# A change to a kernel

A Trainium2 kernel in Tile for eight cores. Each change is traced through the code before it is run; then its result is given, and at the end why.

## The inputs

From the reference program:

~~~python
D_MODEL = 1024
BATCH = 1
SEQ = 512
DEPTH = 1
CHUNK = 64
N_META = 16
META_PAD = CHUNK - N_META
Q_BLOCK = 128
FOX_HEADS = 8
FOX_HEAD_DIM = 64
FOX_WIDTH = FOX_HEADS * FOX_HEAD_DIM
GDN_HEADS = 8
GDN_HEAD_DIM = 64
GDN_WIDTH = GDN_HEADS * GDN_HEAD_DIM
GDN_CONV = 4
D_FF = 2816
FFN_CONV = 3
IN_SPLITS = (3 * FOX_WIDTH, FOX_HEADS, 3 * GDN_WIDTH, GDN_WIDTH, GDN_HEADS, GDN_HEADS, 2 * D_MODEL)
IN_WIDTH = 3 * FOX_WIDTH + FOX_HEADS + 4 * GDN_WIDTH + 2 * GDN_HEADS + 2 * D_MODEL
RMS_EPS = 1e-6
NEG_INF = -1e30
kernel_name = "hybrid_fox_gdn_convffn_meta"
_first_inputs = setup_float32
_narrow_inputs = setup_float32
~~~

The reference program's inputs, by name, type and shape, before any split over the cores:

~~~text
x: bfloat16 [1, 512, 1024]
meta_tokens: bfloat16 [16, 1024]
w_in: bfloat16 [1, 1024, 5656]
fgt_bias: bfloat16 [1, 8]
gdn_conv_w: bfloat16 [1, 4, 1536]
gdn_a_log: bfloat16 [1, 8]
gdn_dt_bias: bfloat16 [1, 8]
gdn_norm_w: bfloat16 [1, 64]
gate_bias: bfloat16 [1, 2048]
w_branch_fox: bfloat16 [1, 512, 1024]
w_branch_gdn: bfloat16 [1, 512, 1024]
w_out: bfloat16 [1, 1024, 1024]
norm_mix_w: bfloat16 [1, 1024]
norm_ffn_w: bfloat16 [1, 1024]
ffn_w_up: bfloat16 [1, 1024, 5632]
ffn_conv_w: bfloat16 [1, 3, 5632]
ffn_conv_b: bfloat16 [1, 5632]
ffn_w_down: bfloat16 [1, 2816, 1024]
norm_final_w: bfloat16 [1024]
~~~

## The kernel

This version passes the check below. Parts that the changes do not touch are left out, as marked.

~~~python
import numpy as np
import ml_dtypes
from concourse import mybir
import concourse.bass as bass
BF = mybir.dt.bfloat16
F = mybir.dt.float32
AF = mybir.ActivationFunctionType
OP = mybir.AluOpType
GROUPS = [list(range(8))]
EPS = 1e-6
NEG = -1e30
P = 106
NB = 5
T = P * NB
HALF = [(0, 3), (3, 2)]
KA = 6
LEVELS = (2, 4, 8, 16, 32, 64)
def input_shard_spec():
    return {}
def _consts():
    i = np.arange(128)
    p, f = i[:, None], i[None, :]
# ... lines 23 to 39 left out
def kernel(tc, ins, outs, dbg=None):
    nc = tc.nc
    out = outs[0]
    V, S, G, PE, SP = nc.vector, nc.scalar, nc.gpsimd, nc.tensor, nc.sync
# ... lines 44 to 48 left out
    with tc.sbuf_pool(name="sb", bufs=1) as sb, tc.sbuf_pool(name="wk", bufs=2) as wk, \
            tc.psum_pool(name="pp", bufs=6) as pp, tc.psum_pool(name="pq", bufs=1) as pq:
        def ps(shape, dt=F, name="ps"):
            return pp.tile(shape, dt, tag="ps", name=name)
        def mm(o, l, r, start=True, stop=True):
            PE.matmul(o, l, r, start=start, stop=stop, skip_group_check=True)
        x = ins["x"][0]
        meta = ins["meta_tokens"]
        w_in = ins["w_in"][0]
        identb_t = sb.tile([128, 128], BF, name="identb")
        cb = sb.tile([128, cb_np.shape[1]], BF, name="cb")
        cfb = sb.tile([128, 384], BF, name="cfb")
        identf_t = sb.tile([128, 128], F, name="identf")
        cf = sb.tile([128, 384], F, name="cf")
        S.dma_start(out=identb_t[:], in_=ci_d[:, :])
        junkA = sb.tile([128, 1024], BF, name="junkA")
        wz = sb.tile([128, 128], BF, name="wz")
        V.memset(wz[:], 0.0)
        xt = [sb.tile([P, 1024], BF, name=f"xt{b}") for b in range(NB)]
# ... lines 68 to 73 left out
        prowm = sb.tile([8, 128], BF, name="prowm")
        S.dma_start(out=prowm[:], in_=ins["norm_mix_w"][0].rearrange("(k p) -> k p", p=128))
        prow = sb.tile([32, 192], BF, name="prow")
        V.memset(prow[:], 0.0)
        def wload(name, cols):
            n = sum(c[1] for c in cols)
            t = sb.tile([128, 8, n], BF, name=name)
            o = 0
            for off, c in cols:
                SP.dma_start(out=t[:, :, o:o + c], in_=w_in[:, bass.ds(off, c)].rearrange("(k p) c -> p k c", p=128))
                o += c
            return t
        w_gqk = wload("w_gqk", [(pid * 64 + 1544, 64), (pid * 64 + 1544 + 512, 64)])
        w_nat = wload("w_nat", [(pid + 3592, 1), (pid + 3600, 1), (pid + 1536, 1), (pid * 64 + 3080, 64), (pid * 64 + 1024, 64)])
        hs = sb.tile([128, 4], BF, name="hs")
# ... lines 89 to 97 left out
        nw = sb.tile([128, 64], BF, name="nw")
        SP.dma_start(out=nw[:], in_=ins["gdn_norm_w"][0:1, :].partition_broadcast(128))
        xown = sb.tile([66, 1024], BF, name="xown")
        for hf in range(2):
# ... lines 102 to 105 left out
        w_gate = [[sb.tile([128, 4, 1024], BF, name=f"w_gate{i}{kh}", tag=f"big{2 * i + kh}") for kh in range(2)] for i in range(2)]
# ... lines 107 to 109 left out
        w_br = []
        for nm in ("w_branch_fox", "w_branch_gdn"):
            t = sb.tile([128, 4, 1024], BF, name=nm)
            SP.dma_start(out=t[:], in_=ins[nm][0].rearrange("(p e) c -> p e c", e=4))
            w_br.append(t)
        w_o = [sb.tile([128, 4, 1024], BF, name=f"w_o{kh}") for kh in range(2)]
        for k in range(0, 8, 2):
            SP.dma_start(out=w_o[k // 4][:, k % 4:k % 4 + 2], in_=ins["w_out"][0][k * 128:(k + 2) * 128].rearrange("(k p) c -> p k c", p=128))
        w_up = [sb.tile([128, 8, 352], BF, name=f"w_up{g}") for g in range(2)]
# ... lines 119 to 121 left out
        KR = [128, 128, 96]
        prow2 = sb.tile([24, 128], BF, name="prow2")
# ... lines 124 to 130 left out
        w_dn = sb.tile([128, 3, 1024], BF, name="w_dn")
        SP.dma_start(out=w_dn[:, 0:2], in_=ins["ffn_w_down"][0][bass.ds(pid * 352, 256), :].rearrange("(k p) c -> p k c", p=128))
        SP.dma_start(out=w_dn[0:96, 2], in_=ins["ffn_w_down"][0][bass.ds(pid * 352 + 256, 96), :])
        wfb = sb.tile([128, 256], BF, name="wfb")
# ... lines 135 to 137 left out
        identb = identb_t[:]
# ... lines 139 to 142 left out
        esel = cb[0:64, 1152:1600]
# ... lines 144 to 148 left out
        onesf = sb.tile([128, 128], F, name="onesf")
        V.memset(onesf[:], 1.0)
        onesb = sb.tile([128, 1], BF, name="onesb")
        V.memset(onesb[:], 1.0)
        nhalf = sb.tile([128, 8], F, name="nhalf")
        V.memset(nhalf[:], -0.5)
        phalf = sb.tile([128, 8], F, name="phalf")
        V.memset(phalf[:], 0.5)
        cst = sb.tile([128, 4], F, name="cst")
        V.memset(cst[:, 1:2], 1.0)
        junkV = sb.tile([128, 1024], BF, name="junkV")
        hTa = [sb.tile([128, KA, n * P], BF, name=f"hTa{h}") for h, (b0, n) in enumerate(HALF)]
        hTb = [sb.tile([128, 8 - KA, n * P], BF, name=f"hTb{h}") for h, (b0, n) in enumerate(HALF)]
        def hTk(h, k):
            return hTa[h][:, k] if k < KA else hTb[h][:, k - KA]
        ss = [sb.tile([P, n], F, name=f"ss{h}") for h, (b0, n) in enumerate(HALF)]
        rstd = [sb.tile([P, n], F, name=f"rstd{h}") for h, (b0, n) in enumerate(HALF)]
        rbc = [sb.tile([128, n * P], F, name=f"rbc{h}") for h, (b0, n) in enumerate(HALF)]
        mixw_t = sb.tile([128, 8], F, name="mixw")
        mixw = mixw_t[:]
        def mixload():
            ptm = ps([128, 8], BF, "ptm")
            PE.transpose(ptm[:], prowm[:], identb[0:8, 0:8])
            V.tensor_copy(mixw_t[:], ptm[:])
        def blk(h, j):
            b = HALF[h][0] + j
            p = ps([128, KA, P], BF, "xT")
            p2 = ps([128, 8 - KA, P], BF, "xT2")
            for k in range(8):
                PE.transpose(p[:, k] if k < KA else p2[:, k - KA], xt[b][:, k * 128:(k + 1) * 128], identb[0:P, 0:P])
            V.tensor_tensor(hTa[h][:, :, j * P:(j + 1) * P], p[:, 0:KA], mixw[:, 0:KA].unsqueeze(2).to_broadcast([128, KA, P]), OP.mult)
            for k in range(KA, 8):
                S.activation(hTb[h][:, k - KA, j * P:(j + 1) * P], p2[:, k - KA], AF.Copy, scale=mixw[:, k:k + 1])
        def sqs(h, j):
            b = HALF[h][0] + j
            acc = ss[h][:, j:j + 1]
            if b % 2 == 0:
                S.activation(junkA[0:P, :], xt[b][:], AF.Square, accum_out=acc)
            else:
                V.tensor_tensor_reduce(junkV[0:P, :], xt[b][:], xt[b][:], 1.0, 0.0, OP.mult, OP.add, acc)
        def stat(h):
            n = HALF[h][1]
            V.tensor_scalar(ss[h][:], ss[h][:], 1.0 / 1024, EPS, OP.mult, OP.add)
            G.tensor_tensor(rstd[h][:], ss[h][:], nhalf[0:P, 0:n], OP.pow)
        def rbcs(h):
            n = HALF[h][1]
            pr = ps([128, n * P], F, "pr")
            for j in range(n):
                mm(pr[:, j * P:(j + 1) * P], rstd[h][:, j:j + 1].to_broadcast([P, 128]), identf[0:P, 0:P])
            S.copy(rbc[h][:], pr[:])
        def proj(w, h, M, lo=0):
            n = HALF[h][1] * P
            p = ps([128, n], F, "proj")
            for k in range(8):
                mm(p[lo:lo + M], w[:, k, :], hTk(h, k), start=k == 0, stop=k == 7)
            return p
        uqk = [sb.tile([128, 3 + n * P], BF, name=f"uqk{h}") for h, (b0, n) in enumerate(HALF)]
        uvq = [sb.tile([128, 3 + n * P], BF, name=f"uvq{h}") for h, (b0, n) in enumerate(HALF)]
        V.memset(uqk[0][:, 0:3], 0.0)
        V.memset(uvq[0][:, 0:3], 0.0)
        def evac(u, h, p):
            n = HALF[h][1] * P
            V.tensor_tensor(u[h][:, 3:3 + n], p[:], rbc[h][:], OP.mult)
            if h == 0:
                V.tensor_copy(u[1][:, 0:3], u[0][:, 3 * P:3 * P + 3])
        nall = sb.tile([P, NB, 131], F, name="nall")
        znat = nall[:, :, 3:67]
        vnat = sb.tile([P, NB, 64], BF, name="vnat")
        fba = nall
        def nat(h):
            b0, n = HALF[h]
            for j in range(n):
                b = b0 + j
                p = ps([P, 131], F, "nat")
                for k in range(8):
                    mm(p[:], hTk(h, k)[:, j * P:(j + 1) * P], w_nat[:, k, :], start=k == 0, stop=k == 7)
                V.tensor_scalar(nall[:, b], p[:], rstd[h][:, j:j + 1], None, OP.mult)
        hsf = sb.tile([128, 4], F, name="hsf")
        y = sb.tile([P, NB, 2], F, name="y")
        e1 = sb.tile([P, NB, 2], F, name="e1")
        A_ = sb.tile([128, 1], F, name="A_")
        beta = sb.tile([P, NB], F, name="beta")
        sp = sb.tile([P, NB, 2], F, name="sp")
        g = sb.tile([P, NB], F, name="g")
        spf = sb.tile([P, NB], F, name="spf")
        def soft():
            V.tensor_scalar(y[:, :, 0], fba[:, :, 2], hsf[0:P, 0:1], -1.0, OP.add, OP.mult)
            V.tensor_scalar(y[:, :, 1], fba[:, :, 1], hsf[0:P, 2:3], None, OP.add)
            S.activation(e1[:], y[:], AF.Abs)
            S.activation(e1[:], e1[:], AF.Exp, scale=-1.0)
            S.activation(A_[:], hsf[:, 3:4], AF.Exp)
            S.activation(beta[:], fba[:, :, 0], AF.Tanh, scale=0.5)
            S.activation(e1[:], e1[:], AF.Ln, bias=cst[0:P, 1:2])
        def soft1():
            V.scalar_tensor_tensor(sp[:], y[:], 0.0, e1[:], OP.max, OP.add)
            V.tensor_scalar(g[:], sp[:, :, 1], A_[0:P], -1.0, OP.mult, OP.mult)
            for h, (b0, n) in enumerate(HALF):
                V.tensor_tensor(gl_[h][:], stril[0:P, 0:P].unsqueeze(1).to_broadcast([P, n, P]),
                                g[:, b0:b0 + n].unsqueeze(2).to_broadcast([P, n, P]), OP.mult)
            G.tensor_scalar(beta[:], beta[:], 0.5, 0.5, OP.mult, OP.add)
            G.tensor_copy(spf[:], sp[:, :, 0])
        pgs = []
        def decay_mm():
            pg = ps([P, 2, NB], F, "pg")
            mm(pg[:, 0], triu[0:P, 0:P], g[:])
            mm(pg[:, 1], onesf[0:P, 0:P], g[:])
            pgs.append(pg)
        ge = sb.tile([P, 3, NB], F, name="ge")
        e = sb.tile([P, 3, NB], F, name="e")
        def decay():
            pg = pgs[0]
            V.tensor_copy(ge[:, 0], pg[:, 0])
            V.tensor_copy(ge[:, 2], pg[:, 1])
            V.tensor_tensor(ge[:, 1], ge[:, 2], ge[:, 0], OP.subtract)
            S.activation(e[:], ge[:], AF.Exp)
        DT = [sb.tile([P, n, P], F, name=f"DT{h}") for h, (b0, n) in enumerate(HALF)]
        gl_ = [sb.tile([P, n, P], F, name=f"gl{h}") for h, (b0, n) in enumerate(HALF)]
        def dts(h):
            b0, n = HALF[h]
            W = ps([P, n, P], F, "W")
            mm(W[:], identb[0:P, 0:P], maskT[0:P, 0:P].unsqueeze(1).to_broadcast([P, n, P]), True, False)
            for i in range(n):
                mm(W[:, i], gl_[h][:, i], triu[0:P, 0:P], False, i == n - 1)
            return lambda: S.activation(DT[h][:], W[:], AF.Exp)
        par = sb.tile([128, 8], F, name="par")
        cdq = [sb.tile([128, 128], BF, name=f"cdq{j}") for j in range(4)]
        cdv = [sb.tile([64, 64], BF, name=f"cdv{j}") for j in range(4)]
        def cwts():
            pt = ps([128, 2, 4], BF, "pt")
            PE.transpose(pt[:, 0], prow[0:4, 0:128], identb[0:4, 0:4])
            PE.transpose(pt[0:64, 1], prow[0:4, 128:192], identb[0:4, 0:4])
            V.tensor_copy(par[:, 0:4], pt[:, 0])
            V.tensor_copy(par[0:64, 4:8], pt[0:64, 1])
            for j in range(4):
                V.tensor_scalar(cdq[j][:], identb, par[:, j:j + 1], None, OP.mult)
            for j in range(4):
                S.activation(cdv[j][:], identb[0:64, 0:64], AF.Copy, scale=par[0:64, 4 + j:5 + j])
        kvT = [sb.tile([128, n * P], BF, name=f"kvT{h}") for h, (b0, n) in enumerate(HALF)]
        qT = [sb.tile([64, n * P], BF, name=f"qT{h}") for h, (b0, n) in enumerate(HALF)]
        sqk = [sb.tile([64, n * P], BF, name=f"sqk{h}") for h, (b0, n) in enumerate(HALF)]
        sqq = [sb.tile([64, n * P], BF, name=f"sqq{h}") for h, (b0, n) in enumerate(HALF)]
        def conv(h, kv):
            n = HALF[h][1] * P
            if kv:
# ... lines 293 to 297 left out
                d, M = kvT[h], 128
            else:
                p = ps([64, n], F, "convq")
                for j in range(4):
                    mm(p[:], cdq[j][:, 0:64], uqk[h][:, j:j + n], j == 0, j == 3)
                d, M = qT[h], 64
            th = wk.tile([128, 3 * P], F, name="th")
            def fin_():
                S.activation(th[0:M, 0:n], p[:], AF.Tanh, scale=0.5)
                V.scalar_tensor_tensor(d[:], th[0:M, 0:n], 1.0, p[:], OP.add, OP.mult)
                if kv:
                    V.tensor_tensor(sqk[h][:], d[0:64], d[0:64], OP.mult)
                else:
                    S.activation(sqq[h][:], d[0:64], AF.Square)
            return fin_
        zs = sb.tile([P, NB, 64], F, name="zs")
        nwf = sb.tile([128, 64], F, name="nwf")
        dd = [dict(), dict()]
        def gdn(h):
            b0, n = HALF[h]
            r = dd[h]
            def t_(shape, dt, name):
                return sb.tile(shape, dt, name=f"{name}_{h}")
            def ck(t, i):
                return t[:, i * P:(i + 1) * P]
            def bcm(m):
                return m[0:P, 0:P].unsqueeze(1).to_broadcast([P, n, P])
            css = ps([P, 2, 4], F, "css")
            for i in range(n):
                mm(css[:, 0, i:i + 1], ck(sqk[h], i), onesb[0:64, :])
            KK = ps([P, n, P], F, "KK")
# ... lines 329 to 332 left out
            kn = t_([P, n], F, "kn")
            V.tensor_scalar(kn[:], css[:, 0, 0:n], 4e-6, None, OP.add)
            V.reciprocal(c[:], kn[:])
            V.tensor_tensor(c[:], c[:], beta[:, b0:b0 + n], OP.mult)
            yield
            NT = t_([P, n, P], BF, "NT")
# ... lines 339 to 341 left out
            for i in range(n):
                PE.transpose(pn[:, i], ck(kvT[h], i), identb)
            U = wk.tile([P, n, P], BF, name=f"U{h}")
            V.tensor_tensor(U[:], NT[:], bcm(m1T), OP.mult)
            V.tensor_tensor(U[:], U[:], bcm(identb), OP.add)
            NmT = []
            for li in range(6):
                t = t_([P, n, P], BF, f"NmT{li}")
                (V if li < 2 else G).tensor_tensor(t[:], NT[:], bcm(mT[li]), OP.mult)
                NmT.append(t)
            G.tensor_tensor(kn[:], kn[:], phalf[0:P, 0:n], OP.pow)
            yield
            pT0 = ps([P, n, P], BF, "pT0")
            for i in range(n):
                PE.transpose(pT0[:, i], U[:, i], identb[0:P, 0:P])
            Tt = wk.tile([P, n, P], BF, name=f"T{h}")
            S.copy(Tt[:], pT0[:])
            yield
            kvn = t_([P, n, 128], BF, "kvn")
            S.copy(kvn[:], pn[:])
            for li in range(6):
                pX = ps([P, n, P], F, "pX")
                for i in range(n):
                    mm(pX[:, i], NmT[li][:, i], Tt[:, i])
                X = wk.tile([P, n, P], BF, name=f"X{h}")
                if h == 0:
                    V.tensor_copy(X[:], pX[:])
                else:
                    S.copy(X[:], pX[:])
                yield
                last = li == 5
# ... lines 373 to 375 left out
                if not last:
                    pT = ps([P, n, P], F, "pT")
                    mm(pT[:], identb[0:P, 0:P], Tt[:], True, False)
                    for i in range(n):
                        mm(pT[:, i], U[:, i], X[:, i], False, i == n - 1)
                    Tt = wk.tile([P, n, P], BF, name=f"T{h}")
                    S.copy(Tt[:], pT[:])
                Un = wk.tile([P, n, P], BF, name=f"U{h}")
                V.tensor_tensor(Un[:], pU[:], U[:], OP.add)
                U = Un
                if li == 0:
                    rhs = t_([P, n, 128], BF, "rhs")
                    kt = t_([P, n, 64], BF, "kt")
                    ce = t_([P, 3, n], F, "ce")
                    V.tensor_scalar(ce[:, 0], kn[:], 0.5, None, OP.mult)
                    V.tensor_scalar(ce[:, 1], e[:, 0, b0:b0 + n], -1.0, None, OP.mult)
                    V.tensor_tensor(ce[:, 2], c[:], e[:, 1, b0:b0 + n], OP.mult)
                    def bce(i):
                        return ce[:, i].unsqueeze(2).to_broadcast([P, n, 64])
                    G.tensor_tensor(rhs[:, :, 0:64], kvn[:, :, 64:128], bce(0), OP.mult)
                    G.tensor_tensor(rhs[:, :, 64:128], kvn[:, :, 0:64], bce(1), OP.mult)
                    G.tensor_tensor(kt[:], kvn[:, :, 0:64], bce(2), OP.mult)
                if li == 3:
                    KQ = ps([P, n, P], F, "KQ")
                    for i in range(n):
                        mm(KQ[:, i], ck(kvT[h], i)[0:64], ck(qT[h], i))
                    AT = t_([P, n, P], BF, "AT")
                    for i in range(n):
                        V.scalar_tensor_tensor(AT[:, i], KQ[:, i], c[:, i:i + 1], DT[h][:, i], OP.mult, OP.mult)
                if li == 4:
# ... lines 406 to 408 left out
                    qe = t_([P, n], F, "qe")
                    V.tensor_scalar(qe[:], css[:, 0:n], 64e-6, 64 * 4e-12, OP.mult, OP.add)
                if last:
                    r["U"] = U
# ... lines 413 to 417 left out
            if h == 0:
                V.tensor_copy(vk[:], pv[:])
            else:
                S.copy(vk[:], pv[:])
            yield
            pM = ps([64, n, 64], F, "pM")
            for i in range(n):
                mm(pM[:, i], vk[:, i, 64:128], kt[:, i], True, False)
                mm(pM[:, i], cdI[:, b0 + i], identb[0:64, 0:64], False, True)
            pB = ps([64, n, 64], F, "pB")
            for i in range(n):
                mm(pB[:, i], kt[:, i], vk[:, i, 0:64])
            MT = t_([64, n, 64], BF, "MT")
            S.copy(MT[:], pM[:])
            Bs = t_([64, n, 64], F, "Bs")
            V.tensor_copy(Bs[:], pB[:])
            r.update(AT=AT, qe=qe, Bs=Bs, MT=MT, vk=vk)
            yield
        qd = [sb.tile([64, n, P], F, name=f"qd{h}", tag=f"gl{h}") for h, (b0, n) in enumerate(HALF)]
        cdI = sb.tile([64, NB, 64], BF, name="cdI")
        def qdec(h):
            b0, n = HALF[h]
            p = ps([64, n, P], F, "Vp")
            for i in range(n):
                mm(p[:, i], g[:, b0 + i:b0 + i + 1].to_broadcast([P, 64]), triu[0:P, 0:P])
            S.activation(qd[h][:], p[:], AF.Exp)
            V.tensor_tensor(qd[h][:], qd[h][:], qT[h][:].rearrange("p (n t) -> p n t", n=n), OP.mult)
        def qmat(h):
            b0, n = HALF[h]
            r = dd[h]
            pQ = ps([64, n, P], F, "pQ")
            for i in range(n):
                mm(pQ[:, i], r["vk"][:, i, 64:128], r["AT"][:, i])
            QM = sb.tile([64, n, P], BF, name=f"QM_{h}")
            V.tensor_tensor(QM[:], pQ[:], qd[h][:], OP.add)
            r["QM"] = QM
        onf = sb.tile([P, NB, 64], BF, name="onf")
        fk = sb.tile([128, T], BF, name="fk")
        nc8 = sb.tile([P, T], F, name="nc8")
        def slots(dst, src):
            pot = ps([64, T], BF, "pot")
            for b in range(NB):
                PE.transpose(pot[:, b * P:(b + 1) * P], src[:, b], identb[0:P, 0:P])
            V.tensor_copy(dst[:, :, 0:64].rearrange("p s (h t) -> p h s t", h=2), pot[:, 16:528].rearrange("p (h s t) -> p h s t", h=2, s=8))
            V.tensor_copy(dst[:, :, 64:66], pot[:, 14:16].unsqueeze(1).to_broadcast([64, 8, 2]))
        def a2a(dst, src):
            with tc.collective(replica_groups=GROUPS, shared_outs=[dst[:]], sems=1) as cc:
                inc = cc.remote_dma_broadcast_einops(dst[:], src[:], remote_sem=cc.sems[0], rearrange="R (d e) S f -> S (R d) e f", sizes={"e": 4})
                cc.wait_inc(cc.sems[0], inc, acquire=[dst[:]])
        osl = [sb.tile([64, 8, 66], BF, name=f"osl{i}") for i in range(2)]
        orc = [sb.tile([128, 4, 66], BF, name=f"orc{i}") for i in range(2)]
        pre = sb.tile([P, NB], F, name="pre")
        def fkp(h):
            b0, n = HALF[h]
            p = proj(w_fk, h, 64, 64)
            V.tensor_tensor(fk[64:128, b0 * P:(b0 + n) * P], p[64:128], rbc[h][64:128], OP.mult)
        def prefix():
            G.memset(pre[:, 0:1], 0.0)
            for b in range(4):
                G.tensor_tensor(pre[:, b + 1:b + 2], pre[:, b:b + 1], spf[:, b:b + 1], OP.add)
        def csum(h):
            b0, n = HALF[h]
            pc = ps([P, n, P], F, "pc")
            for i in range(n):
                mm(pc[:, i], spf[:, b0 + i:b0 + i + 1].to_broadcast([P, P]), triu[0:P, 0:P], True, False)
                mm(pc[:, i], pre[:, b0 + i:b0 + i + 1].to_broadcast([P, P]), onesf[0:P, 0:P], False, True)
            S.activation(nc8[:, b0 * P:(b0 + n) * P], pc[:].rearrange("p n t -> p (n t)"), AF.Copy, scale=8.0)
        def foxb(b):
            h = 0 if b < 3 else 1
            j = b - HALF[h][0]
            nk = (b + 1) * P
            lq = uvq[h][64:128, 3 + j * P:3 + (j + 1) * P]
            pieces = [(0, nk)] if nk <= 512 else [(0, 4 * P), (4 * P, P)]
            s2 = wk.tile([P, T], F, name="s2")
            mx = wk.tile([P, 2], F, name="mx")
            for pi, (k0, w) in enumerate(pieces):
                sp_ = pq.tile([128, 512], F, name="S_", tag="S_") if pi == 0 else ps([128, 512], F, "S_2")
                dg = k0 + w == nk
                mm(sp_[0:P, 0:w], lq, fk[64:128, k0:k0 + w], True, not dg)
                if dg:
                    mm(sp_[0:P, w - P:w], identb[0:P, 0:P], foxm[0:P, 0:P], False, True)
                V.tensor_tensor_reduce(s2[:, k0:k0 + w], sp_[0:P, 0:w], nc8[:, k0:k0 + w], 0.125, -3e38, OP.add, OP.max, mx[:, pi:pi + 1])
            if len(pieces) > 1:
                V.tensor_tensor(mx[:, 0:1], mx[:, 0:1], mx[:, 1:2], OP.max)
            V.tensor_scalar(mx[:, 0:1], mx[:, 0:1], -1.0, None, OP.mult)
            yield
            pb = wk.tile([P, T], BF, name="pb")
            lsum = wk.tile([P, 1], F, name="lsum")
            S.activation(pb[:, 0:nk], s2[:, 0:nk], AF.Exp, bias=mx[:, 0:1], accum_out=lsum[:])
            yield
            V.reciprocal(lsum[:], lsum[:])
            pP = ps([P, NB, P], BF, "pP")
            for jj in range(b + 1):
                PE.transpose(pP[:, jj], pb[:, jj * P:(jj + 1) * P], identb[0:P, 0:P])
            PT = wk.tile([P, NB, P], BF, name="PT")
            S.copy(PT[:, 0:b + 1], pP[:, 0:b + 1])
            yield
            pO = ps([P, 64], F, "pO")
            for jj in range(b + 1):
                mm(pO[:], PT[:, jj], vnat[:, jj], jj == 0, jj == b)
            S.activation(onf[:, b], pO[:], AF.Copy, scale=lsum[:])
            yield
        def foxy():
            for q in range(2):
                py = ps([128, 4, 66], F, "pyf")
                for k in range(4):
                    for ee in range(4):
                        mm(py[:, k], w_br[0][:, ee, (q * 4 + k) * 128:(q * 4 + k + 1) * 128], orc[0][:, ee], ee == 0, ee == 3)
                V.scalar_tensor_tensor(mf[q][:], gth[0][:, q * 4:q * 4 + 4], 1.0, py[:], OP.add, OP.mult)
                yield
        mf = [sb.tile([128, 4, 66], F, name=f"mf{q}") for q in range(2)]
        gth = [sb.tile([128, 8, 66], F, name=f"gth{gi}") for gi in range(2)]
        parl = sb.tile([128, 32], F, name="parl")
        ffnw = parl[:, 8:16]
        gb = sb.tile([128, 16], F, name="gb")
        hTo = sb.tile([128, 8, 66], BF, name="hTo")
        def gates_pre():
            so_ = sb.tile([66, 1], F, name="sown")
            S.activation(junkA[0:66, :], xown[:], AF.Square, accum_out=so_[:])
            V.tensor_scalar(so_[:], so_[:], 1.0 / 1024, EPS, OP.mult, OP.add)
            G.tensor_tensor(so_[:], so_[:], nhalf[0:66, 0:1], OP.pow)
            V.tensor_scalar(nwf[:], nw[:], 0.5, None, OP.mult)
            zt = sb.tile([P, NB, 64], F, name="zt", tag="junkV")
            S.activation(zt[:], znat, AF.Tanh, scale=0.5)
            V.scalar_tensor_tensor(zs[:], zt[:], 1.0, znat, OP.add, OP.mult)
            G.tensor_tensor(zs[:], zs[:], nwf[0:P].unsqueeze(1).to_broadcast([P, NB, 64]), OP.mult)
            yield
            ptl = ps([128, 32], BF, "ptl")
            PE.transpose(ptl[:], prow[:, 0:128], identb[0:32, 0:32])
            V.tensor_copy(parl[:], ptl[:])
            xnf = sb.tile([66, 1024], F, name="xnf")
            V.tensor_scalar(xnf[:], xown[:], so_[:], None, OP.mult)
            V.tensor_scalar(gb[:], parl[:, 16:32], 0.5, None, OP.mult)
            yield
            for q in range(2):
                p = ps([128, 4, 66], F, "xoT")
                for k in range(4):
                    PE.transpose(p[:, k], xnf[:, (q * 4 + k) * 128:(q * 4 + k + 1) * 128], identf[0:66, 0:66])
                V.tensor_tensor(hTo[:, q * 4:q * 4 + 4], p[:], mixw[:, q * 4:q * 4 + 4].unsqueeze(2).to_broadcast([128, 4, 66]), OP.mult)
                yield
        def gates():
            for q in range(4):
# ... lines 560 to 566 left out
                for k4 in range(4):
                    cc_ = q * 4 + k4
                    S.activation(gth[cc_ // 8][:, cc_ % 8], p[:, k4], AF.Tanh, scale=0.5, bias=gb[:, cc_:cc_ + 1])
                yield
        def chain(*gs):
            for g_ in gs:
                yield from g_
        ga = gdn(0)
        gb_ = gdn(1)
        gt = gates()
        fy = foxy()
        gp = gates_pre()
        l1 = chain(foxb(0), foxb(2), foxb(4))
        l2 = chain(foxb(1), foxb(3))
        done = set()
        def step(s):
            if id(s) in done:
                return
            try:
                next(s)
            except StopIteration:
                done.add(id(s))
        ET = mybir.EngineType
        with tc.manual_schedule(engines={ET.PE, ET.Activation, ET.DVE, ET.Pool}):
            pw_ = pq.tile([128, 512], F, name="pw_", tag="pw_")
            def warm(c):
                for i in range(c):
                    mm(pw_[:].rearrange("p (a b) -> p a b", a=4), wz[:], wz[:].unsqueeze(1).to_broadcast([128, 4, 128]), True, True)
            warm(7)
            mixload()
            blk(0, 0)
            sqs(0, 0)
            sqs(0, 1)
            blk(0, 1)
            warm(1)
            blk(0, 2)
            sqs(0, 2)
            warm(1)
            blk(1, 0)
            blk(1, 1)
# ... lines 607 to 625 left out
            evac(uvq, 1, pa1)
            f0 = conv(0, True)
            f1 = conv(1, True)
            soft1()
            prefix()
# ... lines 631 to 633 left out
            f1()
            warm(1)
            step(ga)
            step(gb_)
            d0()
            f2 = conv(0, False)
            step(ga)
            d1()
            step(gb_)
            f2()
            f3 = conv(1, False)
            decay_mm()
            f3()
# ... lines 647 to 652 left out
            step(gp)
            rnd = 0
            for b in range(NB):
                G.tensor_scalar(cdI[:, b], identb[0:64, 0:64], e[0:64, 2, b:b + 1], None, OP.mult)
            sent = []
            def fox_send():
                if id(l1) in done and id(l2) in done and not sent:
                    sent.append(1)
                    slots(osl[0], onf)
                    a2a(orc[0], osl[0])
            while "U" not in dd[0] or "U" not in dd[1]:
                step(ga)
                step(gb_)
                if rnd == 0:
                    csum(0)
                    csum(1)
                step(gp)
                if rnd >= 2:
                    step(l1)
# ... lines 672 to 680 left out
            S0 = sb.tile([64, NB, 64], BF, name="Sst")
            og = sb.tile([P, NB, 64], BF, name="og")
            V.tensor_copy(S0[:, 1], dd[0]["Bs"][:, 0])
            def scan(i):
                r = dd[0 if i < 3 else 1]
                ii = i if i < 3 else i - 3
                pS = ps([64, 64], F, "pS")
                mm(pS[:], r["MT"][:, ii], S0[:, i])
                V.tensor_tensor(S0[:, i + 1], pS[:], r["Bs"][:, ii], OP.add)
            def outp(h):
                b0, n = HALF[h]
                r = dd[h]
                po = ps([P, n, 64], F, "po")
                for i in range(n):
                    b = b0 + i
                    mm(po[:, i], r["AT"][:, i], r["vk"][:, i, 0:64], True, b == 0)
                    if b:
                        mm(po[:, i], r["QM"][:, i], S0[:, b], False, True)
                yield
                o2 = sb.tile([P, n, 64], F, name=f"o2{h}", tag=f"DT{h}")
                S.activation(o2[:], po[:], AF.Square)
                o_ = sb.tile([P, n, 64], F, name=f"o_{h}", tag=f"rbc{h}")
                V.tensor_tensor(o_[:], po[:], zs[:, b0:b0 + n], OP.mult)
                so = sb.tile([P, n], F, name=f"so{h}")
                V.reduce_sum(so[:], o2[:], axis=mybir.AxisListType.X)
                V.scalar_tensor_tensor(so[:], so[:], 1.0 / 64, r["qe"][:], OP.mult, OP.add)
                G.tensor_tensor(so[:], so[:], nhalf[0:P, 0:n], OP.pow)
                yield
                V.tensor_tensor(og[:, b0:b0 + n], o_[:], so[:].unsqueeze(2).to_broadcast([P, n, 64]), OP.mult)
                yield
            oA, oB = outp(0), outp(1)
# ... lines 712 to 727 left out
                step(l1)
                step(l2)
            fox_send()
            step(oA)
            for _ in range(60):
                step(gt)
            step(oB)
            slots(osl[1], og)
            warm(4)
        a2a(orc[1], osl[1])
        with tc.manual_schedule(engines={ET.PE, ET.Activation, ET.DVE, ET.Pool}):
            for _ in range(3):
                step(fy)
            warm(2)
        h2f = [sb.tile([128, 8, 258], BF, name=f"h2f{hf}", tag=f"big{hf}") for hf in range(2)]
        rec = [sb.tile([128, 8, 256], BF, name=f"rec{hf}", tag=f"big{2 + hf}") for hf in range(2)]
        mr = [sb.tile([128, 4, 66], BF, name=f"mr{q}") for q in range(2)]
        for q in range(2):
            py = ps([128, 4, 66], F, "pyg")
            for k in range(4):
                for ee in range(4):
                    mm(py[:, k], w_br[1][:, ee, (q * 4 + k) * 128:(q * 4 + k + 1) * 128], orc[1][:, ee], ee == 0, ee == 3)
            mg = sb.tile([128, 4, 66], F, name=f"mg{q}")
            V.scalar_tensor_tensor(mg[:], gth[1][:, q * 4:q * 4 + 4], 1.0, py[:], OP.add, OP.mult)
            V.tensor_tensor(mr[q][:], mg[:], mf[q][:], OP.add)
        ev = [sb.tile([128, 8, 256], BF, name="ev0", tag="w_branch_fox")] + [sb.tile([64, 8, 256], BF, name=f"ev{1 + i}", tag=("w_branch_gdn", "hTa0")[i]) for i in range(2)]
        with tc.collective(replica_groups=GROUPS, shared_outs=[t[:] for t in h2f + rec + ev], sems=7) as cc, \
                tc.manual_schedule(engines={ET.PE, ET.Activation, ET.DVE, ET.Pool}):
            h1 = sb.tile([66, 1024], F, name="h1", tag="xnf")
            h1h = sb.tile([66, 1024], BF, name="h1h", tag="xt0")
            h1l = sb.tile([64, 1024], BF, name="h1l", tag="xt1")
            s1 = sb.tile([66, 2], F, name="s1")
            pws = []
            for c in range(2):
                p = ps([66, 512], F, "pw")
                for k in range(8):
                    mm(p[:], mr[k // 4][:, k % 4], w_o[k // 4][:, k % 4, c * 512:(c + 1) * 512], k == 0, k == 7)
                cs = slice(c * 512, (c + 1) * 512)
                V.scalar_tensor_tensor(h1[:, cs], p[:], 0.5, xown[:, cs], OP.mult, OP.add)
                S.activation(junkA[0:66, 0:512], h1[:, cs], AF.Square, scale=1.0 / 32, accum_out=s1[:, c:c + 1])
                (S.copy if c == 0 else V.tensor_copy)(h1h[:, cs], h1[:, cs])
            warm(2)
            ph = ps([128, 8, 66], BF, "ph")
            for k in range(8):
                PE.transpose(ph[:, k], h1h[:, k * 128:(k + 1) * 128], identb[0:66, 0:66])
            warm(3)
            r1 = sb.tile([66, 1], F, name="r1")
            V.scalar_tensor_tensor(r1[:], s1[:, 0:1], EPS, s1[:, 1:2], OP.add, OP.add)
            r2 = sb.tile([66, 1], F, name="r2")
            G.tensor_tensor(r2[:], r1[:], nhalf[0:66, 0:1], OP.pow)
            hw_ = sb.tile([128, 8, 66], F, name="hw_", tag="junkV")
            V.tensor_tensor(hw_[:], ph[:], ffnw.unsqueeze(2).to_broadcast([128, 8, 66]), OP.mult)
            prr = ps([128, 66], F, "prr")
            mm(prr[:], r2[:].to_broadcast([66, 128]), identf[0:66, 0:66])
            h2s = [sb.tile([128, 8, 34 - 2 * hf], BF, name=f"h2s{hf}") for hf in range(2)]
            V.tensor_tensor(h2s[0][:, :, 0:32], hw_[:, :, 0:32], prr[:, 0:32].unsqueeze(1).to_broadcast([128, 8, 32]), OP.mult)
            V.tensor_tensor(h2s[0][:, :, 32:34], hw_[:, :, 64:66], prr[:, 64:66].unsqueeze(1).to_broadcast([128, 8, 2]), OP.mult)
            V.tensor_tensor(h2s[1][:], hw_[:, :, 32:64], prr[:, 32:64].unsqueeze(1).to_broadcast([128, 8, 32]), OP.mult)
            V.tensor_copy(h2f[0][:, :, 0:2], h2s[0][:, :, 32:34])
            for hf in range(2):
                inc = cc.remote_dma_broadcast_einops(h2f[hf][:, :, 2:258], h2s[hf][:, :, 0:32], remote_sem=cc.sems[hf], repeat="R p k f -> S p k (R f)")
                cc.wait_inc(cc.sems[hf], inc, acquire=[h2f[hf][:]])
            V.tensor_tensor(h1l[:], h1[0:64], h1h[0:64], OP.subtract)
            pt2 = ps([128, 32], BF, "pt2")
            PE.transpose(pt2[:, 0:24], prow2[:], identb[0:24, 0:24])
            par2 = sb.tile([128, 24], F, name="par2")
            S.copy(par2[:], pt2[:, 0:24])
            tot = pq.tile([128, 2, 256], F, name="tot", tag="S_")
            mm(tot[:].rearrange("p a (b c) -> p (a b) c", b=2), wz[:], wz[:].unsqueeze(1).to_broadcast([128, 4, 128]), True, False)
            for src in (h1h, h1l):
                warm(2)
                for hf in range(2):
                    lo = hf * 224 + 96
                    for q in range(4):
                        mm(tot[:, hf], esel[:, lo - 32 * q:lo + 128 - 32 * q], src[0:64, q * 256:(q + 1) * 256], False, False)
            V.tensor_copy(h2f[1][:, :, 0:2], h2f[0][:, :, 256:258])
            actT = [[sb.tile([128, 256], BF, name=f"actT{k}{hf}") for hf in range(2)] for k in range(3)]
            def up(k, hf):
                R_ = KR[k]
                cv = []
                for gi in range(2):
                    p = ps([R_, 258], F, "pu")
                    for kk in range(8):
                        mm(p[:], w_up[gi][:, kk, k * 128:k * 128 + R_], h2f[hf][:, kk], kk == 0, kk == 7)
                    pc0 = gi * 12 + k * 4
                    a0 = wk.tile([128, 256], F, name=f"a0{gi}", tag=("s2", "a01")[gi])
                    S.activation(a0[0:R_], p[:, 2:258], AF.Identity, scale=par2[0:R_, pc0 + 2:pc0 + 3], bias=par2[0:R_, pc0 + 3:pc0 + 4])
                    V.scalar_tensor_tensor(a0[0:R_], p[:, 1:257], par2[0:R_, pc0 + 1:pc0 + 2], a0[0:R_], OP.mult, OP.add)
                    V.scalar_tensor_tensor(a0[0:R_], p[:, 0:256], par2[0:R_, pc0:pc0 + 1], a0[0:R_], OP.mult, OP.add)
                    cv.append(a0)
                th = wk.tile([128, 256], F, name="thf", tag="th")
                S.activation(th[0:R_], cv[0][0:R_], AF.Tanh, scale=0.5)
                V.scalar_tensor_tensor(th[0:R_], th[0:R_], 1.0, cv[0][0:R_], OP.add, OP.mult)
                o4 = actT[k][hf][0:R_].rearrange("p (b r i) -> p r b i", b=2, r=8)
                G.tensor_tensor(o4, th[0:R_].rearrange("p (r b i) -> p r b i", b=2, r=8), cv[1][0:R_].rearrange("p (r b i) -> p r b i", b=2, r=8), OP.mult)
            part = [[sb.tile([128, 2, 2, 256], BF, name=f"part{hf}{ch}", tag=("w_o0", "xt2", "w_o1", "xt3")[2 * hf + ch]) for ch in range(2)] for hf in range(2)]
            def send(hf, ch):
                inc = cc.remote_dma_broadcast_einops(rec[hf][ch * 64:(ch + 1) * 64], part[hf][ch][:].rearrange("p q b c -> p (q b) c"), remote_sem=cc.sems[2 + hf], rearrange="R (S i) j c -> S (j i) R c", sizes={"i": 16})
                if ch == 1:
                    cc.wait_inc(cc.sems[2 + hf], 2 * inc, acquire=[rec[hf][:]])
            def down(hf, mid=None):
                pd = {}
                for ks in ((0, 1), (2,)):
                    for ch in range(2):
                        for b in range(2):
# ... lines 833 to 837 left out
                            if 2 in ks:
                                dst = part[hf][ch][:, :, b]
                                src = p[:].rearrange("p (q c) -> p q c", q=2)
                                if b == 0 or hf == 0:
                                    S.activation(dst, src, AF.Copy, scale=0.5)
                                else:
                                    V.tensor_scalar(dst, src, 0.5, None, OP.mult)
                        if 2 in ks:
                            send(hf, ch)
                    if mid is not None:
                        mid()
                        mid = None
            sf = [sb.tile([128, 1], F, name=f"sf{hf}") for hf in range(2)]
            def total(hf):
                for r in range(8):
                    mm(tot[:, hf], identb, rec[hf][:, r], False, r == 7)
                S.activation(junkA[:, 0:256], tot[:, hf], AF.Square, scale=1.0 / 32, accum_out=sf[hf][:])
            def pows(hf):
                pf2 = ps([128, 1], F, "pf2")
                mm(pf2[:], quadm, sf[hf][:])
                rf = sb.tile([128, 1], F, name=f"rf{hf}")
                V.tensor_scalar(rf[:], pf2[:], EPS, None, OP.add)
                rf2 = sb.tile([128, 1], F, name=f"rf2{hf}")
                G.tensor_tensor(rf2[:], rf[:], nhalf[:, 0:1], OP.pow)
                return rf2
            def final(hf, rf2):
                fin = sb.tile([128, 256], BF, name=f"fin{hf}")
                V.scalar_tensor_tensor(fin[:], tot[:, hf], rf2[:], wfb[:], OP.mult, OP.mult)
                for i in range(1 + hf):
                    n = 128 // (1 + hf)
                    e_ = ev[hf + i]
                    inc = cc.remote_dma_broadcast_einops(e_[:], fin[i * n:(i + 1) * n], remote_sem=cc.sems[4 + hf + i], repeat="R p f -> S p R f")
                    cc.wait_inc(cc.sems[4 + hf + i], inc, acquire=[e_[:]])
                    for q in range(n // 32):
                        o = out[0].rearrange("(h r t) (q c) -> h q t r c", h=2, t=32, q=4)[hf, q + 2 * i]
                        (SP, S)[hf * (q % 2)].dma_start(out=o, in_=e_[q * 32:(q + 1) * 32])
# ... lines 874 to 882 left out
            final(0, rfs[0])
            warm(8)
            total(1)
            final(1, pows(1))
        if dbg is not None:
            dbg(locals())
~~~

## The check

Each version is built for the chip and then run in the instruction-level simulator with its race detector on. The run must end, and the outputs must be finite and agree with the reference within bounds. A version can fail by a data race, a semaphore race, a deadlock, NaN or inf, wrong values, a read of memory that it has not written, or a refusal by the build. The simulator fills memory that was never written with NaN and refuses most reads of bytes that still belong to an earlier tile. Tile gives a tile its slot at its first write; tiles of one tag take their slots in the order in which the code first writes them, while other ready work may be reordered; a deadlock over slots is found when the kernel is built.

## Change 1, to the kernel above

~~~diff
--- before.py
+++ after.py
@@ -460,10 +460,9 @@
                 PE.transpose(pot[:, b * P:(b + 1) * P], src[:, b], identb[0:P, 0:P])
             V.tensor_copy(dst[:, :, 0:64].rearrange("p s (h t) -> p h s t", h=2), pot[:, 16:528].rearrange("p (h s t) -> p h s t", h=2, s=8))
             V.tensor_copy(dst[:, :, 64:66], pot[:, 14:16].unsqueeze(1).to_broadcast([64, 8, 2]))
-        def a2a(dst, src):
-            with tc.collective(replica_groups=GROUPS, shared_outs=[dst[:]], sems=1) as cc:
-                inc = cc.remote_dma_broadcast_einops(dst[:], src[:], remote_sem=cc.sems[0], rearrange="R (d e) S f -> S (R d) e f", sizes={"e": 4})
-                cc.wait_inc(cc.sems[0], inc, acquire=[dst[:]])
+        def a2a(i):
+            inc = ca.remote_dma_broadcast_einops(orc[i][:], osl[i][:], remote_sem=ca.sems[i], rearrange="R (d e) S f -> S (R d) e f", sizes={"e": 4})
+            ca.wait_inc(ca.sems[i], inc, acquire=[orc[i][:]])
         osl = [sb.tile([64, 8, 66], BF, name=f"osl{i}") for i in range(2)]
         orc = [sb.tile([128, 4, 66], BF, name=f"orc{i}") for i in range(2)]
         pre = sb.tile([P, NB], F, name="pre")
@@ -525,12 +524,13 @@
                         mm(py[:, k], w_br[0][:, ee, (q * 4 + k) * 128:(q * 4 + k + 1) * 128], orc[0][:, ee], ee == 0, ee == 3)
                 V.scalar_tensor_tensor(mf[q][:], gth[0][:, q * 4:q * 4 + 4], 1.0, py[:], OP.add, OP.mult)
                 yield
-        mf = [sb.tile([128, 4, 66], F, name=f"mf{q}") for q in range(2)]
+        mf = [sb.tile([128, 4, 66], BF, name=f"mf{q}") for q in range(2)]
         gth = [sb.tile([128, 8, 66], F, name=f"gth{gi}") for gi in range(2)]
         parl = sb.tile([128, 32], F, name="parl")
         ffnw = parl[:, 8:16]
         gb = sb.tile([128, 16], F, name="gb")
         hTo = sb.tile([128, 8, 66], BF, name="hTo")
+        xT = sb.tile([128, 8, 66], BF, name="xT")
         def gates_pre():
             so_ = sb.tile([66, 1], F, name="sown")
             S.activation(junkA[0:66, :], xown[:], AF.Square, accum_out=so_[:])
@@ -542,6 +542,10 @@
             V.scalar_tensor_tensor(zs[:], zt[:], 1.0, znat, OP.add, OP.mult)
             G.tensor_tensor(zs[:], zs[:], nwf[0:P].unsqueeze(1).to_broadcast([P, NB, 64]), OP.mult)
             yield
+            pxT = ps([128, 8, 66], BF, "pxT")
+            for k in range(8):
+                PE.transpose(pxT[:, k], xown[:, k * 128:(k + 1) * 128], identb[0:66, 0:66])
+            S.copy(xT[:], pxT[:])
             ptl = ps([128, 32], BF, "ptl")
             PE.transpose(ptl[:], prow[:, 0:128], identb[0:32, 0:32])
             V.tensor_copy(parl[:], ptl[:])
@@ -587,7 +591,8 @@
             except StopIteration:
                 done.add(id(s))
         ET = mybir.EngineType
-        with tc.manual_schedule(engines={ET.PE, ET.Activation, ET.DVE, ET.Pool}):
+        with tc.collective(replica_groups=GROUPS, shared_outs=[orc[0][:], orc[1][:]], sems=2) as ca, \
+                tc.manual_schedule(engines={ET.PE, ET.Activation, ET.DVE, ET.Pool}):
             pw_ = pq.tile([128, 512], F, name="pw_", tag="pw_")
             def warm(c):
                 for i in range(c):
@@ -659,7 +664,7 @@
                 if id(l1) in done and id(l2) in done and not sent:
                     sent.append(1)
                     slots(osl[0], onf)
-                    a2a(orc[0], osl[0])
+                    a2a(0)
             while "U" not in dd[0] or "U" not in dd[1]:
                 step(ga)
                 step(gb_)
@@ -734,49 +739,54 @@
             step(oB)
             slots(osl[1], og)
             warm(4)
-        a2a(orc[1], osl[1])
-        with tc.manual_schedule(engines={ET.PE, ET.Activation, ET.DVE, ET.Pool}):
-            for _ in range(3):
-                step(fy)
-            warm(2)
+            a2a(1)
         h2f = [sb.tile([128, 8, 258], BF, name=f"h2f{hf}", tag=f"big{hf}") for hf in range(2)]
         rec = [sb.tile([128, 8, 256], BF, name=f"rec{hf}", tag=f"big{2 + hf}") for hf in range(2)]
-        mr = [sb.tile([128, 4, 66], BF, name=f"mr{q}") for q in range(2)]
-        for q in range(2):
-            py = ps([128, 4, 66], F, "pyg")
-            for k in range(4):
-                for ee in range(4):
-                    mm(py[:, k], w_br[1][:, ee, (q * 4 + k) * 128:(q * 4 + k + 1) * 128], orc[1][:, ee], ee == 0, ee == 3)
-            mg = sb.tile([128, 4, 66], F, name=f"mg{q}")
-            V.scalar_tensor_tensor(mg[:], gth[1][:, q * 4:q * 4 + 4], 1.0, py[:], OP.add, OP.mult)
-            V.tensor_tensor(mr[q][:], mg[:], mf[q][:], OP.add)
         ev = [sb.tile([128, 8, 256], BF, name="ev0", tag="w_branch_fox")] + [sb.tile([64, 8, 256], BF, name=f"ev{1 + i}", tag=("w_branch_gdn", "hTa0")[i]) for i in range(2)]
         with tc.collective(replica_groups=GROUPS, shared_outs=[t[:] for t in h2f + rec + ev], sems=7) as cc, \
                 tc.manual_schedule(engines={ET.PE, ET.Activation, ET.DVE, ET.Pool}):
-            h1 = sb.tile([66, 1024], F, name="h1", tag="xnf")
-            h1h = sb.tile([66, 1024], BF, name="h1h", tag="xt0")
-            h1l = sb.tile([64, 1024], BF, name="h1l", tag="xt1")
-            s1 = sb.tile([66, 2], F, name="s1")
-            pws = []
-            for c in range(2):
-                p = ps([66, 512], F, "pw")
-                for k in range(8):
-                    mm(p[:], mr[k // 4][:, k % 4], w_o[k // 4][:, k % 4, c * 512:(c + 1) * 512], k == 0, k == 7)
-                cs = slice(c * 512, (c + 1) * 512)
-                V.scalar_tensor_tensor(h1[:, cs], p[:], 0.5, xown[:, cs], OP.mult, OP.add)
-                S.activation(junkA[0:66, 0:512], h1[:, cs], AF.Square, scale=1.0 / 32, accum_out=s1[:, c:c + 1])
-                (S.copy if c == 0 else V.tensor_copy)(h1h[:, cs], h1[:, cs])
-            warm(2)
-            ph = ps([128, 8, 66], BF, "ph")
-            for k in range(8):
-                PE.transpose(ph[:, k], h1h[:, k * 128:(k + 1) * 128], identb[0:66, 0:66])
-            warm(3)
+            h1 = sb.tile([128, 8, 66], F, name="h1", tag="xnf")
+            h1h = sb.tile([128, 8, 66], BF, name="h1h", tag="xt0")
+            h1l = sb.tile([128, 8, 66], BF, name="h1l", tag="xt1")
+            pws = [ps([128, 4, 66], F, f"pw{q}") for q in range(2)]
+            for q in range(2):
+                mm(pws[q][:], wz[:], wz[:, 0:66].unsqueeze(1).to_broadcast([128, 4, 66]), True, False)
+            def wout(src, kq, q, stop=False):
+                for j in range(4):
+                    for k in range(4):
+                        mm(pws[q][:, j], w_o[kq][:, k, (q * 4 + j) * 128:(q * 4 + j + 1) * 128], src[kq][:, k], False, stop and j == 3 and k == 3)
+            for _ in range(3):
+                step(fy)
+            for kq in range(2):
+                for q in range(2):
+                    wout(mf, kq, q)
+            mg = [sb.tile([128, 4, 66], BF, name=f"mg{q}") for q in range(2)]
+            for q in range(2):
+                py = ps([128, 4, 66], F, "pyg")
+                for k in range(4):
+                    for ee in range(4):
+                        mm(py[:, k], w_br[1][:, ee, (q * 4 + k) * 128:(q * 4 + k + 1) * 128], orc[1][:, ee], ee == 0, ee == 3)
+                V.scalar_tensor_tensor(mg[q][:], gth[1][:, q * 4:q * 4 + 4], 1.0, py[:], OP.add, OP.mult)
+            for kq in range(2):
+                for q in range(2):
+                    wout(mg, kq, q, kq == 1)
+            sq = sb.tile([128, 8, 66], F, name="sq", tag="junkA")
+            pr1 = ps([66, 1], F, "pr1")
+            for q in range(2):
+                qs_ = slice(q * 4, q * 4 + 4)
+                V.scalar_tensor_tensor(h1[:, qs_], pws[q][:], 0.5, xT[:, qs_], OP.mult, OP.add)
+                S.activation(sq[:, qs_], h1[:, qs_], AF.Square, scale=1.0 / 32)
+                warm(1)
+                for k in range(q * 4, q * 4 + 4):
+                    mm(pr1[:], sq[:, k], onesf[:, 0:1], k == 0, k == 7)
             r1 = sb.tile([66, 1], F, name="r1")
-            V.scalar_tensor_tensor(r1[:], s1[:, 0:1], EPS, s1[:, 1:2], OP.add, OP.add)
+            V.tensor_scalar(r1[:], pr1[:], EPS, None, OP.add)
             r2 = sb.tile([66, 1], F, name="r2")
             G.tensor_tensor(r2[:], r1[:], nhalf[0:66, 0:1], OP.pow)
             hw_ = sb.tile([128, 8, 66], F, name="hw_", tag="junkV")
-            V.tensor_tensor(hw_[:], ph[:], ffnw.unsqueeze(2).to_broadcast([128, 8, 66]), OP.mult)
+            V.tensor_tensor(hw_[:], h1[:], ffnw.unsqueeze(2).to_broadcast([128, 8, 66]), OP.mult)
+            S.copy(h1h[:], h1[:])
+            warm(2)
             prr = ps([128, 66], F, "prr")
             mm(prr[:], r2[:].to_broadcast([66, 128]), identf[0:66, 0:66])
             h2s = [sb.tile([128, 8, 34 - 2 * hf], BF, name=f"h2s{hf}") for hf in range(2)]
@@ -787,7 +797,7 @@
             for hf in range(2):
                 inc = cc.remote_dma_broadcast_einops(h2f[hf][:, :, 2:258], h2s[hf][:, :, 0:32], remote_sem=cc.sems[hf], repeat="R p k f -> S p k (R f)")
                 cc.wait_inc(cc.sems[hf], inc, acquire=[h2f[hf][:]])
-            V.tensor_tensor(h1l[:], h1[0:64], h1h[0:64], OP.subtract)
+            V.tensor_tensor(h1l[:], h1[:], h1h[:], OP.subtract)
             pt2 = ps([128, 32], BF, "pt2")
             PE.transpose(pt2[:, 0:24], prow2[:], identb[0:24, 0:24])
             par2 = sb.tile([128, 24], F, name="par2")
@@ -797,9 +807,9 @@
             for src in (h1h, h1l):
                 warm(2)
                 for hf in range(2):
-                    lo = hf * 224 + 96
-                    for q in range(4):
-                        mm(tot[:, hf], esel[:, lo - 32 * q:lo + 128 - 32 * q], src[0:64, q * 256:(q + 1) * 256], False, False)
+                    for k in range(8):
+                        q, j = k // 2, k % 2
+                        mm(tot[q * 32:q * 32 + 32, hf, j * 128:(j + 1) * 128], src[:, k, hf * 32:hf * 32 + 32], identb, False, False)
             V.tensor_copy(h2f[1][:, :, 0:2], h2f[0][:, :, 256:258])
             actT = [[sb.tile([128, 256], BF, name=f"actT{k}{hf}") for hf in range(2)] for k in range(3)]
             def up(k, hf):
~~~

### Trace

1. The diff in order.
 - `a2a(i)`: the per-call collective goes; `ca.sems[i]`, `osl[i]` and `orc[i]` are used instead.
 - `mf` becomes BF; new `xT` [128, 8, 66] BF, 1056 bytes per partition.
 - `gates_pre`: eight transposes of `xown` into `pxT` (tag `ps`), then `S.copy` to `xT`.
 - The first schedule opens inside collective `ca` with two semaphores; `a2a(0)` and `a2a(1)` run inside it.
 - The middle schedule and `mr` go; `foxy` now runs inside the `cc` block.
 - `h1`, `h1h`, `h1l` become [128, 8, 66] in tags `xnf`, `xt0`, `xt1`; `pws` is two PSUM tiles; `mg` becomes BF; `ph` and `s1` go.
 - New `sq` [128, 8, 66] F in tag `junkA`; new `pr1` [66, 1] F.
 - `hw_` reads `h1`; `h1l` covers all 66 columns.
 - `tot` gets 32-column matmuls against `identb` in place of `esel`.

2. Collective `ca`. `a2a(0)` increments and waits on `ca.sems[0]`, and `a2a(1)` on `ca.sems[1]`. Each semaphore serves one transfer, and each wait acquires its own `orc[i]`. Could one transfer meet the other's wait? No: the two indices are distinct. `sent` allows `a2a(0)` once. The readers `foxy` (`orc[0]`) and `pyg` (`orc[1]`) come after the two calls. Nothing wrong appears here.

3. `xT`. `xown[:, k * 128:(k + 1) * 128]` is [66, 128] BF, and `identb[0:66, 0:66]` fits it. `pxT` takes 8 × 66 × 2 = 1056 bytes, under one bank. Each 66-element run is even and starts at a multiple of 132 bytes, so every pair is an aligned word, as the Trainium skill's PSUM page requires of 2-byte transposes. The Scalar engine reads PSUM as BF, which that page allows. `S.copy(xT[:], pxT[:])` fills all of `xT` before `h1` reads it.

4. The `pws` accumulation. `mm(pws[q][:], wz[:], ..., True, False)` writes zeros to all 4 × 66 = 264 columns, 1056 bytes in one bank, and sets their bits. `wout` then runs with `start` False. First trip: `kq=0, q=0, j=0, k=0` multiplies `w_o[0][:, 0, 0:128]` by `mf[0][:, 0]` into `pws[0][:, 0]`. A middle trip, `kq=0, q=1, j=2, k=1`, uses output channels 768 to 895. The last, `mg, kq=1, q=1, j=3, k=3`, has stop set. Input chunk `kq*4+k` and output chunk `q*4+j` match the old product. The operands are BF on both sides. Three calls of `step(fy)` produce both `mf` tiles and then end the generator. The values agree with the old form apart from rounding.

5. PSUM slots. Do the held `pws` tiles block tag `ps`, which has 6 slots? First writes run pw0, pw1, pyf, pyf, pyg, pyg: six tiles. `pr1` is the seventh. Its first matmul follows `h1[:, 0:4]` and `sq[:, 0:4]` in the text, so pw0 has had its only reader by then, and both pyf tiles and both pyg tiles were evacuated earlier. Slots are free without any later instruction. No PSUM cycle follows.

6. `pr1` and the norm. `sq[:, k]` is [128, 66] F and `onesf[:, 0:1]` is [128, 1] F, giving [66, 1]; `k == 0` starts and `k == 7` stops. The 1/32 scale squared is 1/1024, so this is the mean square. The operands are legal.

7. The `tot` matmuls. `src[:, k, hf*32:hf*32+32]` is [128, 32] and `identb` [128, 128], so the output is [32, 128] at partitions 0, 32, 64 or 96, all legal column tiles. For k=5: q=2, j=1, columns 128 to 255, which is channel 640, equal to 5 × 128. The bank was zeroed by the `wz` matmul. The layout matches.

8. Reused tags of `h1`, `h1h`, `h1l`. Each is 2112 or 1056 bytes, against 4096 for `xnf` and 2048 for an `xt`. The last printed reader of `xnf` is `gates_pre`; the `xt` tiles are read in `blk` and `sqs`. `hw_` in `junkV` follows `junkV` and `zt`, whose printed uses also end early. These slots come free.

9. Tag `junkA`. `junkA = sb.tile([128, 1024], BF, name="junkA")` sits in `sb`, which has `bufs=1`, and `sq = sb.tile([128, 8, 66], F, name="sq", tag="junkA")` shares that one slot. `sq` needs 2112 bytes against 2048, so the slot grows by 64 bytes; that is minor. Is the old `junkA` tile dead when `sq` is first written? The old use `S.activation(junkA[0:66, 0:512], h1[:, cs], ...)` was removed, and the `sqs` and `gates_pre` uses are early. But `total(hf)` is untouched and holds `S.activation(junkA[:, 0:256], tot[:, hf], AF.Square, scale=1.0 / 32, accum_out=sf[hf][:])`. The name `junkA` there is still the first tile, not `sq`.

10. Following that. A tile's release depends on all its accessors, so the first `junkA` is released only after the activations in `total`, the last of them from the printed `total(1)`. The first write of `sq`, `S.activation(sq[:, qs_], h1[:, qs_], ...)` with q=0, needs the only slot and must wait for that release. `total(1)` reads `rec[1]`, which comes from `part` and `down`, whose activations come from `h2f`, sent from `h2s`, scaled by `prr`, from `r2`, `r1`, `pr1`, and so from `sq`. Both activations also stand in the Scalar engine's fixed order, `sq` first. The wait closes on itself whatever the schedule.

11. Weighing. The left-out lines of `down` and `gates` cannot end `junkA`'s life before the printed `total(1)`. Collectives, PSUM banks, shapes and arithmetic closed. The one fault is the single `junkA` slot asked for by `sq` while its first tile still has a later use. It is certain on every order and should be met when the slots are assigned at build, before any value exists. The forecast is a deadlock over that slot.

Verdict before the run: it deadlocks (chance of passing: 4 in 100).

### Result

The version deadlocked.

~~~text
concourse.bass_interp.DeadlockException: Deadlock detected!
Tile sq_1595 (needed by I-1598, InstActivation from kernel.py::778) is waiting for a slot of tag 'junkA' of pool 'sb' (bufs=1); all of that tag's slots are held by junkA_114.
If the tiles on a line above must be live at the same time, raise bufs= for their tag or give some of them another tag.
Core 0, ins I-1600, InstMatmult from kernel.py::54 deadlocked waiting for instruction I-1598, InstActivation from kernel.py::778 to complete in instruction I-1600
Core 0, ins I-1601, InstMatmult from kernel.py::54 deadlocked waiting for instruction I-1598, InstActivation from kernel.py::778 to complete in instruction I-1601
Core 0, ins I-1601, InstMatmult from kernel.py::54 deadlocked waiting for instruction I-1600, InstMatmult from kernel.py::54 to start in instruction I-1601
Core 0, ins I-1602, InstMatmult from kernel.py::54 deadlocked waiting for instruction I-1601, InstMatmult from kernel.py::54 to start in instruction I-1602
Core 0, ins I-1605, InstActivation from kernel.py::778 deadlocked waiting for instruction I-1598, InstActivation from kernel.py::778 to start in instruction I-1605
Core 0, ins I-1607, InstMatmult from kernel.py::54 deadlocked waiting for instruction I-1605, InstActivation f
~~~

## Trying a fix

Steps 9 and 10 found this: in the message `sq_1595`, needed by `I-1598`, the first `sq` activation, waits for the one `junkA` slot, held by `junkA_114` until `total(1)`. A repair gives `sq` a slot whose tile is dead. `nc8` offers 2120 bytes for 2112, last read in `foxb`.

~~~diff
--- before.py
+++ after.py
@@ -771,5 +771,5 @@
                 for q in range(2):
                     wout(mg, kq, q, kq == 1)
-            sq = sb.tile([128, 8, 66], F, name="sq", tag="junkA")
+            sq = sb.tile([128, 8, 66], F, name="sq", tag="nc8")
             pr1 = ps([66, 1], F, "pr1")
             for q in range(2):
~~~

`nc8` is written in `csum` and read in `foxb`, whose generators end before `a2a(0)`, so its slot frees without anything from `sq`. The pool grows by nothing, and `junkA` returns to 2048 bytes. Remaining risks lie behind the deadlock: `foxy` and `pyg` now read the `w_br` tiles inside the collective that shares `ev` on their tags, `ca` runs directly into `cc`, and `mf` and `mg` are rounded separately. None shows as a definite fault, so a pass is likelier. Chance of passing: 77 in 100.

The patched version passed the check.

The pass confirms that the slot of `junkA` was the only fault the check finds, and that tag `nc8` is free in time. It does not prove the risks named in the forecast harmless elsewhere, and the patched version was not run on a chip. The patch cures the fault for the check and keeps the whole change. `sq` must now wait for the last reader of `nc8`, which is early. A tag of its own would also end the wait, but it would add 2112 bytes per partition, and the text printed does not show whether the pool has that room.

## Why change 1 failed

The rule that decides the case is that Tile frees a slot only after every accessor of its tile, in whichever helper the access stands; here pool `sb` has `bufs=1`. Before the change `junkA` was one scratch tile with no second tile in its tag, so its late use in `total` had nobody waiting behind it. After the change the first write of `sq` waits for the use in `total`, which itself comes after `sq`, by its data and in the Scalar engine's order.

On a chip. The build stops while the instructions are being ordered, so no program exists and nothing reaches a chip.

The trace in hindsight. Steps 9 and 10 decided it, and the message confirms both the tag and the holder; that the activations in `total` keep the holder alive is read from the code.

Step 5 is true: the count is right for this block, and the pyf and pyg tiles are freed by their own Vector reads, so its close stands.

Step 8 rested on printed readers, with parts left out. The patched version, which differs from the failing one only in the tag of `sq`, bears out the closes of steps 2 to 8 for the simulator.

To carry over. When a new tile is given the tag of an older tile in a one-buffer pool, search for every later use of the older tile's name, including helper functions called further down, and check whether that use depends on the new tile or stands behind its first write in the fixed order of an engine.
